# A change to a kernel

A Trainium2 kernel in raw Bass for eight cores. Each change is traced through the code before it is run; then its result is given, and at the end why.

## The inputs

From the reference program:

~~~python
D_MODEL = 1024
BATCH = 2
SEQ = 8192
DEPTH = 1
HEAD_DIM = 64
N_Q_HEADS = D_MODEL // HEAD_DIM
N_KV_HEADS = N_Q_HEADS // 8
GROUP = N_Q_HEADS // N_KV_HEADS
WINDOW = 128
BLOCK = 128
ATTN_WIDTH = N_Q_HEADS * HEAD_DIM
KV_WIDTH = N_KV_HEADS * HEAD_DIM
CONV_WIDTH = D_MODEL
CONV_K = 3
N_BRANCH = 2
D_FF = -(-8 * D_MODEL // (3 * 256)) * 256
IN_WIDTH = ATTN_WIDTH + 2 * KV_WIDTH + 3 * CONV_WIDTH + N_BRANCH * D_MODEL
N_MOD = 6
EPS = 1e-6
kernel_name = "hybrid_swa_sink_shortconv_gated_merge_adaln_block"
def setup_inputs(seed: int = 0) -> dict:
    key = jax.random.key(seed)
    ks = jax.random.split(key, 16)
    f32 = jnp.float32
    nrm = lambda k, shape, s: jax.random.normal(k, shape, f32) * s
    return {
        "x": nrm(ks[0], (BATCH, SEQ, D_MODEL), 1.0),
        "c": nrm(ks[1], (BATCH, D_MODEL), 1.0),
        "w_ada": nrm(ks[2], (DEPTH, D_MODEL, N_MOD * D_MODEL), D_MODEL ** -0.5),
        "b_ada": nrm(ks[3], (DEPTH, N_MOD * D_MODEL), 0.02),
        "g_mix": 1.0 + nrm(ks[4], (DEPTH, D_MODEL), 0.02),
        "w_in": nrm(ks[5], (DEPTH, D_MODEL, IN_WIDTH), D_MODEL ** -0.5),
        "b_in": nrm(ks[6], (DEPTH, IN_WIDTH), 0.02),
        "sinks": nrm(ks[7], (DEPTH, N_Q_HEADS), 0.5),
        "conv_w": nrm(ks[8], (DEPTH, CONV_K, CONV_WIDTH), CONV_K ** -0.5),
        "w_out": nrm(ks[9], (DEPTH, D_MODEL, D_MODEL), D_MODEL ** -0.5),
        "g_ffn": 1.0 + nrm(ks[10], (DEPTH, D_MODEL), 0.02),
        "w_ffn_in": nrm(ks[11], (DEPTH, D_MODEL, 2 * D_FF), D_MODEL ** -0.5),
        "w_ffn_out": nrm(ks[12], (DEPTH, D_FF, D_MODEL), D_FF ** -0.5),
        "g_final": 1.0 + nrm(ks[13], (D_MODEL,), 0.02),
    }
~~~

## The kernel

This version passes the check below. Parts that the changes do not touch are left out, as marked.

~~~python
import contextlib
import numpy as np
import concourse.bass as bass
import concourse.mybir as mybir
from concourse.bass_utils import run_bass_kernel_spmd
F32 = mybir.dt.float32
BF16 = mybir.dt.bfloat16
AF = mybir.ActivationFunctionType
ALU = mybir.AluOpType
AX = mybir.AxisListType
D = 1024
NT = 2048
NTH = NT + 128
DFF = 2816
NFC = 22
FGROUPS = [list(range(0, 8)), list(range(8, 15)), list(range(15, 22))]
NZ = 50
EPS = 1e-6
NCORES = 8
CW = 410
NCST = 163
class Op:
    __slots__ = ("eng", "fns", "deps", "cost", "prio", "dma", "nbytes", "idx", "sem", "value", "need",
# ... lines 24 to 29 stand in the diff
        self.prio = 0.0
        self.sem_prev = {}
    def _touch(self, space, lo, hi):
        segs = self.segs.setdefault(space, [])
# ... lines 34 to 37 left out
        while a < b:
            m = (a + b) // 2
            if segs[m][1] <= lo:
# ... lines 41 to 44 left out
        pos = lo
        new = []
        j = i
        while j < n and segs[j][0] < hi:
            s = segs[j]
            if s[0] > pos:
# ... lines 51 to 53 left out
                pos = s[0]
# ... lines 55 to 57 left out
            if s[1] > hi:
# ... lines 59 to 62 left out
                pos = hi
            else:
                new.append(s)
                out.append(s)
                pos = s[1]
# ... lines 68 to 74 left out
    def op(self, eng, fns, reads=(), writes=(), cost=0.3, dma=None, nbytes=0, prio=None, after=(), lat=0.0):
        o = Op()
        o.eng, o.cost, o.dma, o.nbytes, o.lat = eng, cost, dma, nbytes, lat
        o.fns = fns if isinstance(fns, list) else [fns]
        o.idx = len(self.ops)
        o.prio = self.prio if prio is None else prio
        o.deps = {}
        o.need = False
        for iv in reads:
            for s in self._touch(*iv):
                if s[2] is not None:
                    o.deps[s[2].idx] = "raw"
                s[3].append(o)
        for iv in writes:
            for s in self._touch(*iv):
                if s[2] is not None:
                    o.deps.setdefault(s[2].idx, "waw")
                for rd in s[3]:
                    if rd is not o:
                        o.deps.setdefault(rd.idx, "war")
                s[2] = o
                s[3] = []
        for p in after:
            o.deps.setdefault(p.idx, "raw")
        if dma is not None:
            if dma in self.sem_prev:
                o.deps[self.sem_prev[dma].idx] = "raw"
            self.sem_prev[dma] = o
        o.deps.pop(o.idx, None)
        self.ops.append(o)
        return o
    def schedule(self):
# ... lines 107 to 109 left out
        for o in ops:
            o.left = len(o.deps)
            for d in o.deps:
                ops[d].users.append(o)
        ready = {e: [] for e in self.ENGS}
        for o in ops:
            if o.left == 0:
                o.start = 0.0
                ready[o.eng].append(o)
        free = {e: 0.0 for e in self.ENGS}
        dma_free = 0.0
# ... lines 121 to 133 stand in the diff
            order[e].append(o)
            o.start = t
            free[e] = t + o.cost
            if o.dma is not None:
                begin = max(free[e] + 1.2, dma_free)
                dma_free = begin + o.nbytes / 300e3
                o.end = dma_free + 1.0
            else:
                o.end = free[e]
            done += 1
            for u in o.users:
                kind = u.deps[o.idx]
# ... lines 146 to 158 left out
    def link(self):
# ... lines 160 to 168 left out
        for e in self.ENGS:
            for o in self.order[e]:
                if o.dma is not None:
                    dcnt[o.dma] = dcnt.get(o.dma, 0) + 16
                    o.sem, o.value = o.dma, dcnt[o.dma]
# ... lines 174 to 183 left out
        while len(placed) < total:
            moved = False
            for e in self.ENGS:
                while ptr[e] < len(self.order[e]):
# ... lines 188 to 207 left out
                    waits[o.idx] = ws
# ... lines 209 to 215 left out
    def replay(self, eng, engine, sems):
        for o in self.order[eng]:
            for s, v in self.waits[o.idx].items():
# ... lines 219 to 222 left out
            if o.dma is not None:
                ins.then_inc(sems[o.dma], 16)
            elif o.need:
                ins.then_inc(sems[eng], 1)
class Buf:
    def __init__(self, nc, name, offset, n, dt):
        self.t = nc.alloc_sbuf_tensor_at(name, [128, n], dt, offset=offset)
        self.at, self.n = offset, n
# ... lines 231 to 234 left out
    def iv(self, a=0, b=None):
        b = self.n if b is None else b
        return ("s", self.at + a * self.es, self.at + b * self.es)
def act_us(n, ptr=1):
    return 0.17 + 0.09 * ptr + n * 0.000833
def dve_us(n, rate=1.0, psum=False):
    return (0.21 if psum else 0.17) + n * 0.00104 / rate
def pool_us(n):
    return 0.15 + n * 0.0023
MM = 0.2158
def build_program():
    nc = bass.Bass("TRN2", target_bir_lowering=False)
    P = Prog()
# ... lines 248 to 253 stand in the diff
    wada_d = din("w_ada_l", [6, 128, 8192])
    win_d = din("w_in_l", [NZ, 128, 1024])
    wout_d = din("w_out_l", [8, 128, 1024])
    wfi_d = din("w_fi_l", [2 * NFC, 128, 1024])
    wfo_d = din("w_fo_l", [NFC, 128, 1024])
# ... lines 259 to 261 left out
    A_X = base
    A_H = A_X + 65536
    A_MG = A_H + 34816
    A_K = A_MG + 32768
    A_V = A_K + 4352
    A_WS = A_V + 4352
    A_AT = A_WS + 16384
    A_C = A_AT + 48384
    def buf(name, at, n, dt):
        return Buf(nc, name, at, n, dt)
    X = buf("xres", A_X, 16384, F32)
    H = buf("h", A_H, 8 * NTH, BF16)
    MG = buf("mg", A_MG, 16384, BF16)
    KT = buf("kT", A_K, NTH, BF16)
    VS = buf("vS", A_V, NTH, BF16)
    WS = buf("ws", A_WS, 8192, BF16)
    QT = buf("qT", A_AT, 2048, BF16)
    U = buf("u", A_AT + 4096, 2052, F32)
    CV = buf("cv", A_AT + 12320, 2048, F32)
    TA = buf("ta", A_AT + 20512, 2048, F32)
    CX = buf("cx", A_AT + 28704, 820, F32)
    TG = buf("tg", A_AT + 32000, 1024, F32)
    RD = buf("rden", A_AT + 36096, 512, F32)
# ... lines 285 to 295 stand in the diff
    SQ = buf("sq", A_AT + 28704, 1536, F32)
    ACC = buf("acc", A_AT, 1024, F32)
# ... lines 298 to 315 stand in the diff
    cst_iv = CST.iv()
    es = contextlib.ExitStack()
    with es:
        psum = es.enter_context(nc.psum_tensor("psum", [128, 4096], F32))
        def bank(b, n=1):
            return psum[:, b * 512:(b + n) * 512]
        def pv_(b, n=1):
            return ("p", b, b + n)
        banks = [0, 1, 2, 3]
        rot = [0]
        def nb():
            rot[0] += 1
            return banks[rot[0] % len(banks)]
        def h_iv(col, n):
            return [H.iv(k * NTH + col, k * NTH + col + n) for k in range(8)]
        def hk(k, col, n):
            return H[k * NTH + col, k * NTH + col + n]
# ... lines 333 to 356 stand in the diff
        for co in range(8):
            zsrc[NZ + co] = (wout_d, co)
        zloaded = set()
        def load_z(zi, after=()):
            if zi in zloaded or zi not in zsrc:
                return
            zloaded.add(zi)
            src, i = zsrc[zi]
            s = zi % 8
            P.op("pool", lambda e: e.dma_start(out=WS[s * 1024, (s + 1) * 1024], in_=src[i]),
# ... lines 367 to 376 stand in the diff
        P.op("act", lambda e: e.activation(out=SCF.t[:], in_=cst(O_C, 8), func=AF.Silu), reads=[cst_iv], writes=[SCF.iv()], cost=1.5)
        P.op("dve", lambda e: e.tensor_copy(out=SCB.t[:], in_=SCF.t[:]), reads=[SCF.iv()], writes=[SCB.iv()], cost=0.17)
        P.op("dve", lambda e: e.tensor_copy(out=SCREP.t[:].rearrange("p (k n) -> p k n", k=8),
                                            in_=SCF.t[:].rearrange("p (k o) -> p k o", o=1).to_broadcast([128, 8, 32])),
             reads=[SCF.iv()], writes=[SCREP.iv()], cost=0.5)
        P.op("dve", lambda e: e.tensor_scalar(out=HB.t[:], in0=cst(O_BIN, NZ), scalar1=0.5, scalar2=None, op0=ALU.mult),
             reads=[cst_iv], writes=[HB.iv()], cost=0.2)
        P.op("act", lambda e: e.activation(out=ESINK.t[:], in_=cst(O_SINK, 8), func=AF.Exp), reads=[cst_iv], writes=[ESINK.iv()], cost=1.5)
        def rstd_of(total, n, sd):
            b = nb()
            P.op("pe", [lambda e: e.matmul(bank(b)[:, 0:n], lhsT=ONESF.t[:], rhs=total[0][total[1], total[1] + n], start=True, stop=True)],
                 reads=[ONESF.iv(), total[0].iv(total[1], total[1] + n)], writes=[pv_(b)], cost=4 * n / 2400 + 0.2)
            d, o = sd
            P.op("act", lambda e: e.activation(out=d[o, o + n], in_=bank(b)[:, 0:n], func=AF.Sqrt, bias=EPSC.t[:], scale=1.0 / D),
                 reads=[pv_(b), EPSC.iv()], writes=[d.iv(o, o + n)], cost=act_us(n))
            P.op("dve", lambda e: e.reciprocal(out=d[o + n, o + 2 * n], in_=d[o, o + n]),
                 reads=[d.iv(o, o + n)], writes=[d.iv(o + n, o + 2 * n)], cost=0.1 + n * 0.0066)
        def scaled(src, a, n, rs, hcol, eng):
            d, o = rs
            P.op(eng, lambda e: e.tensor_tensor(out=h3[:, :, hcol:hcol + n], in0=src[a, a + 8 * n].rearrange("p (k t) -> p k t", k=8),
                                                in1=d[o, o + n].rearrange("p (o t) -> p o t", o=1).to_broadcast([128, 8, n]), op=ALU.mult),
                 reads=[src.iv(a, a + 8 * n), d.iv(o, o + n)], writes=h_iv(hcol, n),
                 cost=dve_us(8 * n) if eng == "dve" else pool_us(8 * n))
        def affine(hcol, n, acol, shcol, ivs):
            for k in range(8):
                P.op("dve", lambda e, k=k: e.tensor_scalar(out=hk(k, hcol, n), in0=hk(k, hcol, n), scalar1=acol[:, k:k + 1],
# ... lines 403 to 422 stand in the diff
                P.op("pe", [lambda e, k=k, j=j: e.matmul(bank(b)[:, j:j + 1], lhsT=st[k * 1024 + j * 128, k * 1024 + (j + 1) * 128],
                                                         rhs=SCB[k, k + 1], start=(k == 0 and j == 0), stop=(k == 7 and j == 7),
                                                         skip_group_check=True) for j in range(8)],
                     reads=[st.iv(k * 1024, (k + 1) * 1024), SCB.iv()], writes=[pv_(b)], cost=0.8)
            P.op("dve", lambda e: e.tensor_tensor(out=MODC[v * 8, v * 8 + 8], in0=bank(b)[:, 0:8], in1=cst(O_BADA + 8 * v, 8), op=ALU.add),
                 reads=[pv_(b), cst_iv], writes=[MODC.iv(v * 8, v * 8 + 8)], cost=0.2)
        mods_cols(1, WA[0], 0)
# ... lines 430 to 441 stand in the diff
        def used(zi):
            uses[zi] -= 1
            if uses[zi] == 0:
                load_z(zi + 8)
        def group(zi, col, n):
            s = zi % 8
            b = nb()
            P.op("pe", [lambda e, k=k: e.matmul(bank(b)[:, 0:n], lhsT=WS[s * 1024 + k * 128, s * 1024 + (k + 1) * 128],
                                                rhs=hk(k, col, n), start=(k == 0), stop=(k == 7)) for k in range(8)],
                 reads=[WS.iv(s * 1024, (s + 1) * 1024)] + h_iv(col, n), writes=[pv_(b)], cost=8 * max(n / 2400 + 0.0025, 0.1))
            used(zi)
            return b
        def bias(zi):
            return cst(O_BIN + zi)
        def k_tile(col, n):
# ... lines 457 to 463 stand in the diff
                 reads=[pv_(b), cst_iv], writes=[VT.iv(0, n)], cost=act_us(n))
            m = n // 128
# ... lines 466 to 486 stand in the diff
            P.op("act", lambda e: e.activation(out=TA[512 * t, 512 * t + 512], in_=bank(b), func=AF.Tanh, scale=0.5, bias=HB[z, z + 1]),
                 reads=[pv_(b), HB.iv()], writes=[TA.iv(512 * t, 512 * t + 512)], cost=act_us(512))
        cxn = [0]
        def cx_tile(c, j):
            b = group(ZB(c, CX_), 126 + CW * j, CW)
            o = (cxn[0] % 2) * CW
            P.op("act", lambda e: e.activation(out=CX[o, o + CW], in_=bank(b)[:, 0:CW], func=AF.Identity, bias=bias(ZB(c, CX_))),
                 reads=[pv_(b), cst_iv], writes=[CX.iv(o, o + CW)], cost=act_us(CW))
        def cc_tile(c, j):
            b = group(ZB(c, CC_), 126 + CW * j, CW)
# ... lines 497 to 542 left out
        def scores(c, s):
            fns = []
            ivs = []
            for x, kb in enumerate(kbs(s)):
                lo = 128 if kb < 0 else 0
# ... lines 548 to 588 left out
        def post(c, i):
            b = 6 + i % 2
            ro = (i % 2) * 256
# ... lines 592 to 598 left out
            P.op("dve", lambda e: e.tensor_tensor(out=nr, in0=bank(b)[:, 0:256], in1=rd, op=ALU.mult),
                 reads=[pv_(b), riv], writes=[niv], cost=dve_us(256, 1, True))
            P.op("dve", lambda e: e.scalar_tensor_tensor(out=nr, in0=TA[a, a + 256], scalar=1.0, in1=nr, op0=ALU.add, op1=ALU.mult),
                 reads=[TA.iv(a, a + 256), niv], writes=[niv], cost=dve_us(256))
            if i // 2 in conv_done:
                merge(c, i)
            else:
                pending.append((c, i))
        def merge(c, i):
            a = 256 * i
            no = (i % 3) * 256
            m0 = c * 2048 + a
# ... lines 611 to 617 stand in the diff
                                                         rhs=WA[1][(4 * i + q) * 1024 + hf * 512, (4 * i + q) * 1024 + hf * 512 + 512],
                                                         start=(i == 0), stop=(i == 1), skip_group_check=True, tile_position=(0, 32 * q))
                            for i in range(2) for q in range(4)],
                     reads=[WA[1].iv(), SCREP.iv()], writes=[pv_(b)], cost=0.8)
                P.op("act", lambda e, hf=hf, b=b: e.activation(out=MROW[hf * 512, hf * 512 + 512], in_=bank(b), func=AF.Copy),
                     reads=[pv_(b)], writes=[MROW.iv(hf * 512, hf * 512 + 512)], cost=act_us(512, 0))
            dv = ("d", slot, slot + 1)
            P.op("sp", lambda e: e.dma_start(out=mscr_d[slot], in_=MROW.t[0:128:32, :]), reads=[MROW.iv()], writes=[dv],
                 dma="d_mr", cost=0.1, nbytes=16384)
            mo = slot * 32
            P.op("sp", lambda e: e.dma_start(out=MC4[mo, mo + 32].rearrange("p (q j) -> p q j", q=4),
# ... lines 629 to 643 left out
        pos = [100.0]
        def step_pos(n=1):
            pos[0] += n
            P.prio = pos[0]
        def conv_seq(c, with_first):
            seq = []
            for t in range(4):
                for j in ([0, 1] if t == 0 else [t + 1]):
                    seq.append(lambda j=j: cx_tile(c, j))
                    seq.append(lambda j=j: cc_tile(c, j))
                seq.append(lambda t=t: (taps(c, t), cb_tile(c, t)))
                seq.append(lambda t=t: (gc_tile(c, t), conv_ready(t)))
            return seq
# ... lines 657 to 659 left out
        for c in range(8):
            conv_done.clear()
            if c == 0:
                order_t = [[lambda t=t: k_v(t), lambda t=t: q_tile(0, t), lambda t=t: ga_tile(0, t)] for t in range(4)]
                conv = conv_seq(0, True)
# ... lines 665 to 677 stand in the diff
            n = len(seq)
            first = n - 18
            steps = 0
# ... lines 681 to 686 stand in the diff
                    mods_rows(2 * (c - 1) + 1, (3, 4, 2, 5)[2 * (c - 1) + 1])
                if i >= first and steps < 9 and (i - first) % 2 == 1:
                    attn(c, steps)
                    steps += 1
            while steps < 9:
# ... lines 692 to 694 left out
        def xi(tt, co, lo=0, n=512):
            a = (tt * 8 + co) * 512 + lo
            return a, a + n
        sqn = [0]
        def square_add(tt, co, lo, n, acc, addeng):
# ... lines 700 to 708 left out
            P.op(addeng, lambda e: e.tensor_tensor(out=ACC[acc, acc + n], in0=ACC[acc, acc + n], in1=SQ[o, o + n], op=ALU.add),
                 reads=[ACC.iv(acc, acc + n), SQ.iv(o, o + n)], writes=[ACC.iv(acc, acc + n)],
                 cost=pool_us(n) if addeng == "pool" else dve_us(n))
        def w_out(tt, co):
            zi = NZ + co
            s = zi % 8
            b = nb()
            P.op("pe", [lambda e, c=c: e.matmul(bank(b), lhsT=WS[s * 1024 + c * 128, s * 1024 + (c + 1) * 128],
                                                rhs=MG[c * 2048 + tt * 512, c * 2048 + (tt + 1) * 512], start=(c == 0), stop=(c == 7))
                        for c in range(8)],
                 reads=[WS.iv(s * 1024, (s + 1) * 1024)] + [MG.iv(c * 2048 + tt * 512, c * 2048 + (tt + 1) * 512) for c in range(8)],
                 writes=[pv_(b)], cost=8 * MM)
            a0, a1 = xi(tt, co)
            P.op("dve", lambda e: e.scalar_tensor_tensor(out=X[a0, a1], in0=bank(b), scalar=GA1[co, co + 1], in1=X[a0, a1],
# ... lines 723 to 759 stand in the diff
                 reads=[pv_(bs[0])], writes=[SG.iv(o, o + 512)], cost=act_us(512, 0))
            m0 = jl * 2048 + tt * 512
            P.op("dve", lambda e: e.tensor_tensor(out=MG[m0, m0 + 512], in0=bank(bs[1]), in1=SG[o, o + 512], op=ALU.mult),
                 reads=[pv_(bs[1]), SG.iv(o, o + 512)], writes=[MG.iv(m0, m0 + 512)], cost=dve_us(512, 1, True))
        def ff_out(nj, tt, co, lo, n):
            b = nb()
            P.op("pe", [lambda e, jl=jl: e.matmul(bank(b)[:, 0:n], lhsT=FO[jl * 1024 + co * 128, jl * 1024 + (co + 1) * 128],
                                                  rhs=MG[jl * 2048 + tt * 512 + lo, jl * 2048 + tt * 512 + lo + n],
                                                  start=(jl == 0), stop=(jl == nj - 1)) for jl in range(nj)],
                 reads=[FO.iv(jl * 1024 + co * 128, jl * 1024 + (co + 1) * 128) for jl in range(nj)]
                 + [MG.iv(jl * 2048 + tt * 512 + lo, jl * 2048 + tt * 512 + lo + n) for jl in range(nj)],
# ... lines 771 to 776 left out
        def finish_tile(tt, lo, n, i):
            ro = (i % 2) * 1024
            rstd_of((ACC, (i % 2) * 512), n, (RS, ro))
            for co in range(8):
                a0, a1 = xi(tt, co, lo, n)
                P.op("dve", lambda e, co=co, a0=a0, a1=a1: e.scalar_tensor_tensor(
                        out=X[a0, a1], in0=X[a0, a1], scalar=cst(O_GFIN + co), in1=RS[ro + n, ro + 2 * n], op0=ALU.mult, op1=ALU.mult),
                     reads=[X.iv(a0, a1), RS.iv(ro + n, ro + 2 * n), cst_iv], writes=[X.iv(a0, a1)], cost=dve_us(n))
                if co % 2 == 1:
                    s = f"d_o{co // 2}"
                    src = X[tt * 4096 + (co - 1) * 512, tt * 4096 + (co + 1) * 512].rearrange("p (k t) -> p k t", k=2)[:, :, lo:lo + n]
                    dst = out_d[tt, :, (co - 1) * 512:(co + 1) * 512].rearrange("p (k t) -> p k t", k=2)[:, :, lo:lo + n]
# ... lines 789 to 818 stand in the diff
        sems = {}
        for s in list(Prog.ENGS) + sorted(P.dma_cnt):
            sems[s] = es.enter_context(nc.semaphore("s_" + s))
        block = es.enter_context(nc.Block())
        @block.tensor
        def _(eng):
            P.replay("pe", eng, sems)
        @block.scalar
        def _(eng):
            P.replay("act", eng, sems)
        @block.vector
        def _(eng):
            P.replay("dve", eng, sems)
        @block.gpsimd
        def _(eng):
            P.replay("pool", eng, sems)
        @block.sync
        def _(eng):
            P.replay("sp", eng, sems)
# ... lines 838 to 842 left out
def prepare_inputs(x, c, w_ada, b_ada, g_mix, w_in, b_in, sinks, conv_w, w_out, g_ffn, w_ffn_in, w_ffn_out, g_final):
# ... lines 844 to 853 left out
    w_out = np.asarray(w_out, f32)[0]
# ... lines 855 to 875 left out
    convw_col = np.concatenate([conv_w[k][chan_all].T for k in range(3)], axis=1)
    kk = r[:, None]
    qq = r[None, :]
    cur = (kk <= qq).astype(f32)
    prev = (kk > qq).astype(f32)
    zero = np.zeros((128, 128), f32)
    eye = np.eye(128, dtype=f32)
    in_maps = []
    for i in range(NCORES):
        b, qtr = i // 4, i % 4
        s = qtr * NT
# ... lines 887 to 900 stand in the diff
def kernel(x, c, w_ada, b_ada, g_mix, w_in, b_in, sinks, conv_w, w_out, g_ffn, w_ffn_in, w_ffn_out, g_final):
    in_maps = prepare_inputs(x, c, w_ada, b_ada, g_mix, w_in, b_in, sinks, conv_w, w_out, g_ffn, w_ffn_in, w_ffn_out, g_final)
    if "nc" not in _CACHE:
        _CACHE["nc"] = build_program()[0]
    nc = _CACHE["nc"]
    res = run_bass_kernel_spmd(nc, in_maps, core_ids=list(range(NCORES)))
    out = np.empty((2, 4 * NT, D), np.float32)
    for i in range(NCORES):
        o = res.results[i]["out"].reshape(4, 128, 8, 512)
        out[i // 4, (i % 4) * NT:(i % 4 + 1) * NT] = np.transpose(o, (0, 3, 2, 1)).reshape(NT, D)
    return out
~~~

## The check

Each version is built for the chip and then run in the instruction-level simulator with its race detector on. The run must end, and the outputs must be finite and agree with the reference within bounds. A version can fail by a data race, a semaphore race, a deadlock, NaN or inf, wrong values, a read of memory that it has not written, or a refusal by the build. The simulator fills memory that was never written with NaN and refuses most reads of bytes that still belong to an earlier tile. The race detector takes semaphore waits and drains, with what follows from them, as order. Queue order serves between TensorE's matmuls and transposes, except in the row-tile case below; on another engine it does not order a compute instruction's write after an earlier compute instruction's read, whatever the distance. It also counts as data races, when nothing orders them, two engines on one PSUM bank and 32-partition quadrant, reads included; two matmuls from different row tiles of one tiling mode into one bank and quadrant; and two Pool instructions in which different Q7 cores both read or both write the same 16 partitions, the cores being counted from each operand's start partition. A wait on an engine's compute instruction covers its earlier compute instructions. Most reads of SBUF or PSUM bytes last written under another tensor's name are refused, padding included.

## Change 1, to the kernel above

~~~diff
--- before.py
+++ after.py
@@ -24,6 +24,7 @@
                  "start", "end", "clock", "left", "users", "lat")
 class Prog:
     ENGS = ("pe", "act", "dve", "pool", "sp")
+    WINDOW = 0.25
     def __init__(self):
         self.ops = []
         self.segs = {}
@@ -121,13 +122,23 @@
         order = {e: [] for e in self.ENGS}
         done = 0
         while done < len(ops):
-            best = None
+            first = None
             for e in self.ENGS:
                 f = free[e]
                 for o in ready[e]:
-                    k = (max(f, o.start), o.prio, o.idx)
+                    k = max(f, o.start)
+                    if first is None or k < first[0]:
+                        first = (k, e)
+            e = first[1]
+            lim = first[0] + (0.0 if e == "pe" else self.WINDOW)
+            best = None
+            for o in ready[e]:
+                at = max(free[e], o.start)
+                if at <= lim:
+                    k = (o.prio, o.idx)
                     if best is None or k < best[0]:
-                        best = (k, o)
+                        best = (k, o, at)
+            best = ((best[2],), best[1])
             t, o = best[0][0], best[1]
             e = o.eng
             ready[e].remove(o)
@@ -248,6 +259,7 @@
     def din(name, shape):
         return nc.dram_tensor(name, list(shape), F32, kind="ExternalInput").ap()
     xt_d = din("xt", [4, 128, 4096])
+    xtok_d = din("xtok", [4, 128, 4096])
     xhalo_d = din("xhalo", [128, 1024])
     cst_d = din("cst", [128, NCST])
     msk_d = din("msk", [128, 1024])
@@ -285,11 +297,10 @@
     NR = buf("nrm", A_AT + 38144, 768, F32)
     PT = buf("pT", A_AT + 41216, 3072, BF16)
     VT = buf("vT", A_AT + 47360, 512, BF16)
-    SQA = buf("sqA", A_AT + 12320, 4096, F32)
-    SQB = buf("sqB", A_AT + 28704, 4096, F32)
     XH = buf("xh", A_AT, 1024, F32)
-    SQH = buf("sqH", A_AT + 4096, 1024, F32)
-    SQC = buf("sqC", A_MG + 16384, 4096, F32)
+    XN0 = buf("xn0", A_AT + 12320, 4096, BF16)
+    XNH = buf("xnH", A_AT + 20512, 1024, BF16)
+    XN = buf("xn", A_MG + 4096, 4096, BF16)
     WA = [buf("wadaA", A_MG, 8192, BF16), buf("wadaB", A_MG + 16384, 8192, BF16)]
     MROW = buf("mrow", A_MG + 12288, 1024, F32)
     FS = buf("fws", A_AT + 12320, 8192, BF16)
@@ -298,18 +309,21 @@
     RS = buf("rs", A_AT + 4096, 2048, F32)
     SG = buf("sg", A_AT + 41216, 1536, BF16)
     FO = buf("fwo", A_WS, 8192, BF16)
+    F2 = buf("fws2", A_K, 4096, BF16)
+    F3 = buf("fws3", A_AT + 34848, 2048, BF16)
     at = A_C
     places = {}
-    for name, n, dt in (("cst", NCST, F32), ("mask", 1024, BF16), ("onesf", 128, F32), ("onesb", 64, BF16),
+    for name, n, dt in (("cst", NCST, F32), ("mask", 896, BF16), ("onesf", 128, F32), ("onesb", 64, BF16),
                         ("scf", 8, F32), ("scb", 8, BF16), ("screp", 256, BF16), ("esink", 8, F32), ("hb", NZ, F32),
                         ("modc", 48, F32), ("a1", 8, F32), ("a2", 8, F32), ("ga1", 8, F32), ("eps", 1, F32),
-                        ("mc4", 128, F32)):
+                        ("mc4", 128, F32), ("ss", 20, F32), ("rstd", 20, F32), ("ident", 128, BF16)):
         places[name] = buf(name, at, n, dt)
         at += (n * (4 if dt == F32 else 2) + 31) // 32 * 32
     assert at <= 229344, at
     CST, MASK, ONESF, ONESB = places["cst"], places["mask"], places["onesf"], places["onesb"]
     SCF, SCB, SCREP, ESINK, HB = places["scf"], places["scb"], places["screp"], places["esink"], places["hb"]
     MODC, A1, A2, GA1, EPSC, MC4 = places["modc"], places["a1"], places["a2"], places["ga1"], places["eps"], places["mc4"]
+    SS, RSTD, IDENT = places["ss"], places["rstd"], places["ident"]
     O_C, O_BADA, O_GMIX, O_GFFN, O_GFIN, O_BIN, O_SINK, O_CONV, O_FLAG = 0, 8, 56, 64, 72, 80, 130, 138, 162
     def cst(o, n=1):
         return CST[o, o + n]
@@ -333,24 +347,25 @@
         h3 = H.t[:].rearrange("p (k t) -> p k t", k=8)
         P.prio = 0
         P.op("sp", lambda e: e.dma_start(out=CST.t[:], in_=cst_d), writes=[cst_iv], dma="d_cst", cost=0.1, nbytes=83000)
-        P.op("pool", lambda e: e.dma_start(out=MASK.t[:], in_=msk_d), writes=[MASK.iv()], dma="d_msk", cost=0.6, nbytes=524288)
-        P.op("sp", lambda e: e.dma_start(out=XH.t[:], in_=xhalo_d), writes=[XH.iv()], dma="d_xh", cost=0.1, nbytes=524288)
-        def load_x(tt, after=()):
+        P.op("pool", lambda e: e.dma_start(out=IDENT.t[:], in_=msk_d[:, 896:1024]), writes=[IDENT.iv()], dma="d_id", cost=0.6, nbytes=65536)
+        def load_x(tt, src, after=()):
+            last = None
             for q in range(2):
                 a = tt * 4096 + q * 2048
-                P.op("sp", lambda e, a=a, q=q: e.dma_start(out=X[a, a + 2048], in_=xt_d[tt, :, q * 2048:(q + 1) * 2048]),
+                last = P.op("sp", lambda e, a=a, q=q: e.dma_start(out=X[a, a + 2048], in_=src[tt, :, q * 2048:(q + 1) * 2048]),
                      writes=[X.iv(a, a + 2048)], dma=f"d_x{tt}{q}", cost=0.1, nbytes=1048576, after=after)
-        load_x(0)
-        load_x(1)
-        def load_wada(v, st, parts=4):
+            return last
+        load_x(0, xtok_d)
+        P.op("sp", lambda e: e.dma_start(out=XH.t[:], in_=xhalo_d), writes=[XH.iv()], dma="d_xh", cost=0.1, nbytes=524288)
+        def load_wada(v, st, parts=4, after=()):
             w = 8192 // parts
-            last = None
+            out = []
             for q in range(parts):
-                last = P.op("pool", lambda e, q=q: e.dma_start(out=st[q * w, (q + 1) * w], in_=wada_d[v, :, q * w:(q + 1) * w]),
-                            writes=[st.iv(q * w, (q + 1) * w)], dma=f"d_wa{st.at}_{q}", cost=0.7, nbytes=4194304 // parts)
-            return last
+                out.append(P.op("pool", lambda e, q=q: e.dma_start(out=st[q * w, (q + 1) * w], in_=wada_d[v, :, q * w:(q + 1) * w]),
+                                writes=[st.iv(q * w, (q + 1) * w)], dma=f"d_wa{st.at}_{q}", cost=0.7, nbytes=4194304 // parts, after=after))
+            return out
         load_wada(1, WA[0])
-        last_wa = load_wada(0, WA[1])
+        wa_parts = load_wada(0, WA[1])
         zsrc = {}
         for zi in range(NZ):
             zsrc[zi] = (win_d, zi)
@@ -367,10 +382,13 @@
                  writes=[WS.iv(s * 1024, (s + 1) * 1024)], dma=f"d_ws{s}", cost=0.6, nbytes=524288, after=after)
         for zi in range(4):
             load_z(zi)
-        load_x(2, after=(last_wa,))
+        x1 = load_x(1, xtok_d, after=(wa_parts[1],))
         for zi in range(4, 8):
-            load_z(zi)
-        load_x(3, after=(last_wa,))
+            load_z(zi, after=(x1,))
+        P.op("pool", lambda e: e.dma_start(out=MASK.t[:], in_=msk_d[:, 0:896]), writes=[MASK.iv()], dma="d_msk", cost=0.6, nbytes=458752,
+             after=(x1,))
+        x2 = load_x(2, xtok_d, after=(x1,))
+        load_x(3, xtok_d, after=(x2,))
         P.op("dve", lambda e: e.memset(EPSC.t[:], EPS), writes=[EPSC.iv()], cost=0.1)
         P.op("dve", lambda e: e.memset(ONESF.t[:], 1.0), writes=[ONESF.iv()], cost=0.2)
         P.op("dve", lambda e: e.memset(ONESB.t[:], 1.0), writes=[ONESB.iv()], cost=0.2)
@@ -403,20 +421,59 @@
                                                            scalar2=shcol[:, k:k + 1], op0=ALU.mult, op1=ALU.add),
                      reads=ivs + [H.iv(k * NTH + hcol, k * NTH + hcol + n)], writes=[H.iv(k * NTH + hcol, k * NTH + hcol + n)],
                      cost=dve_us(n, 4))
-        def prep(src, a, n, sq, sumeng, muleng, hcol):
-            for q in range(2):
-                w = 4 * n
-                P.op("act", lambda e, q=q, w=w: e.activation(out=sq[q * w, (q + 1) * w], in_=src[a + q * w, a + (q + 1) * w], func=AF.Square),
-                     reads=[src.iv(a + q * w, a + (q + 1) * w)], writes=[sq.iv(q * w, (q + 1) * w)], cost=act_us(w, 0))
-            w = 4 * n
-            while w >= n:
-                P.op(sumeng, lambda e, w=w: e.tensor_tensor(out=sq[0, w], in0=sq[0, w], in1=sq[w, 2 * w], op=ALU.add),
-                     reads=[sq.iv(0, 2 * w)], writes=[sq.iv(0, w)], cost=dve_us(w) if sumeng == "dve" else pool_us(w))
-                w //= 2
-            rstd_of((sq, 0), n, (sq, n))
-            scaled(src, a, n, (sq, 2 * n), hcol, muleng)
-        prep(XH, 0, 128, SQH, "dve", "dve", 0)
-        prep(X, 0, 512, SQA, "dve", "dve", 128)
+        def stats(src, a, nblk, s0, out):
+            for i in range(nblk):
+                P.op("act", lambda e, i=i: e.activation(out=out[i * 1024, (i + 1) * 1024], in_=src[a + i * 1024, a + (i + 1) * 1024],
+                                                        func=AF.Square, accum_out=SS[s0 + i, s0 + i + 1]),
+                     reads=[src.iv(a + i * 1024, a + (i + 1) * 1024)], writes=[out.iv(i * 1024, (i + 1) * 1024), SS.iv(s0 + i, s0 + i + 1)],
+                     cost=1.24)
+        def roots(s0, n):
+            P.op("act", lambda e: e.activation(out=RSTD[s0, s0 + n], in_=SS[s0, s0 + n], func=AF.Sqrt, bias=EPSC.t[:], scale=1.0 / D),
+                 reads=[SS.iv(s0, s0 + n), EPSC.iv()], writes=[RSTD.iv(s0, s0 + n)], cost=1.6)
+            P.op("dve", lambda e: e.reciprocal(out=RSTD[s0, s0 + n], in_=RSTD[s0, s0 + n]),
+                 reads=[RSTD.iv(s0, s0 + n)], writes=[RSTD.iv(s0, s0 + n)], cost=0.16)
+        def scale(src, a, nblk, s0, out, engs):
+            for i in range(nblk):
+                io = dict(reads=[src.iv(a + i * 1024, a + (i + 1) * 1024), RSTD.iv(s0 + i, s0 + i + 1)],
+                          writes=[out.iv(i * 1024, (i + 1) * 1024)])
+                if engs[i] == "act":
+                    P.op("act", lambda e, i=i: e.activation(out=out[i * 1024, (i + 1) * 1024], in_=src[a + i * 1024, a + (i + 1) * 1024],
+                                                            func=AF.Copy, scale=RSTD[s0 + i, s0 + i + 1]), cost=1.15, **io)
+                else:
+                    P.op("dve", lambda e, i=i: e.tensor_scalar(out=out[i * 1024, (i + 1) * 1024], in0=src[a + i * 1024, a + (i + 1) * 1024],
+                                                               scalar1=RSTD[s0 + i, s0 + i + 1], scalar2=None, op0=ALU.mult), cost=0.75, **io)
+        def turn(xn, nblk, hcol, bks, engs):
+            n = nblk * 128
+            per = 1024 // n
+            for g in range(8 // per):
+                b = bks[g] if bks else nb()
+                tp = bank(b).bitcast(BF16)
+                P.op("pe", [lambda e, j=j, i=i, g=g, tp=tp: e.transpose(tp[:, j * n + i * 128:j * n + (i + 1) * 128],
+                                                                 xn[i * 1024 + (g * per + j) * 128, i * 1024 + (g * per + j + 1) * 128],
+                                                                 IDENT.t[:]) for j in range(per) for i in range(nblk)],
+                     reads=[xn.iv(), IDENT.iv()], writes=[pv_(b)], cost=0.105 * per * nblk)
+                for j in range(per):
+                    k = g * per + j
+                    io = dict(reads=[pv_(b), A1.iv(), MODC.iv(0, 8)], writes=[H.iv(k * NTH + hcol, k * NTH + hcol + n)])
+                    src = tp[:, j * n:(j + 1) * n]
+                    if engs[k % len(engs)] == "act":
+                        P.op("act", lambda e, k=k, src=src: e.activation(out=hk(k, hcol, n), in_=src, func=AF.Identity,
+                                                                         bias=MODC[k, k + 1], scale=A1[k, k + 1]), cost=act_us(n), **io)
+                    else:
+                        P.op("dve", lambda e, k=k, src=src: e.tensor_scalar(out=hk(k, hcol, n), in0=src, scalar1=A1[k, k + 1],
+                                                                            scalar2=MODC[k, k + 1], op0=ALU.mult, op1=ALU.add),
+                             cost=dve_us(n, 1, True), **io)
+        def prep(tt):
+            stats(X, tt * 4096, 4, 1 + 4 * tt, XN)
+            roots(1 + 4 * tt, 4)
+            scale(X, tt * 4096, 4, 1 + 4 * tt, XN, ("act", "dve", "act", "dve"))
+        def turned(tt):
+            turn(XN, 4, 128 + 512 * tt, None, ("dve",))
+        stats(X, 0, 4, 1, XN0)
+        stats(XH, 0, 1, 0, XNH)
+        roots(0, 5)
+        scale(X, 0, 4, 1, XN0, ("dve", "act", "dve", "dve"))
+        scale(XH, 0, 1, 0, XNH, ("act",))
         def mods_cols(v, st, half):
             b = nb()
             for k in range(8):
@@ -430,12 +487,8 @@
         P.op("dve", lambda e: e.scalar_tensor_tensor(out=A1.t[:], in0=MODC[8, 16], scalar=1.0, in1=cst(O_GMIX, 8), op0=ALU.add, op1=ALU.mult),
              reads=[MODC.iv(8, 16), cst_iv], writes=[A1.iv()], cost=0.2)
         mods_cols(0, WA[1], 0)
-        sh1 = MODC[0, 8]
-        iv1 = [A1.iv(), MODC.iv(0, 8)]
-        affine(0, 128, A1.t, sh1, iv1)
-        affine(128, 512, A1.t, sh1, iv1)
-        prep(X, 4096, 512, SQB, "pool", "dve", 640)
-        affine(640, 512, A1.t, sh1, iv1)
+        turn(XN0, 4, 128, (4, 5, 6, 7), ("dve", "act"))
+        turn(XNH, 1, 0, None, ("act", "dve"))
         uses = {zi: 4 for zi in range(NZ + 8)}
         for zi in [0, 1] + [2 + 6 * c + which for c in range(8) for which in (2, 3)]:
             uses[zi] = 5
@@ -457,7 +510,7 @@
             b = group(0, col, n)
             P.op("act", lambda e: e.activation(out=KT[col, col + n], in_=bank(b)[:, 0:n], func=AF.Identity, bias=bias(0)),
                  reads=[pv_(b), cst_iv], writes=[KT.iv(col, col + n)], cost=act_us(n))
-        ident = MASK[896, 1024]
+        ident = IDENT.t[:]
         def v_tile(col, n):
             b = group(1, col, n)
             P.op("act", lambda e: e.activation(out=VT[0, n], in_=bank(b)[:, 0:n], func=AF.Identity, bias=bias(1)),
@@ -466,21 +519,20 @@
             b2 = nb()
             tp = bank(b2).bitcast(BF16)
             P.op("pe", [lambda e, i=i: e.transpose(tp[:, i * 128:(i + 1) * 128], VT[i * 128, (i + 1) * 128], ident) for i in range(m)],
-                 reads=[VT.iv(0, n), MASK.iv()], writes=[pv_(b2)], cost=0.1 * m)
+                 reads=[VT.iv(0, n), IDENT.iv()], writes=[pv_(b2)], cost=0.1 * m)
             P.op("dve", lambda e: e.tensor_copy(out=VS[col, col + n], in_=tp[:, 0:n]), reads=[pv_(b2)], writes=[VS.iv(col, col + n)],
                  cost=dve_us(n, 1, True))
-        k_tile(0, 128)
-        v_tile(0, 128)
         def k_v(tt):
             k_tile(128 + 512 * tt, 512)
             v_tile(128 + 512 * tt, 512)
         def ZB(c, which):
             return 2 + 6 * c + which
         Q_, GA_, CX_, CC_, CB_, GC_ = range(6)
+        marks = []
         def q_tile(c, t):
             b = group(ZB(c, Q_), 128 + 512 * t, 512)
-            P.op("act", lambda e: e.activation(out=QT[512 * t, 512 * t + 512], in_=bank(b), func=AF.Identity, bias=bias(ZB(c, Q_))),
-                 reads=[pv_(b), cst_iv], writes=[QT.iv(512 * t, 512 * t + 512)], cost=act_us(512))
+            marks.append(P.op("act", lambda e: e.activation(out=QT[512 * t, 512 * t + 512], in_=bank(b), func=AF.Identity, bias=bias(ZB(c, Q_))),
+                 reads=[pv_(b), cst_iv], writes=[QT.iv(512 * t, 512 * t + 512)], cost=act_us(512)))
         def ga_tile(c, t):
             b = group(ZB(c, GA_), 128 + 512 * t, 512)
             z = ZB(c, GA_)
@@ -611,7 +663,7 @@
             P.op("pool", lambda e: e.tensor_tensor(out=MG[m0, m0 + 256], in0=NR[no, no + 256], in1=CV[a, a + 256], op=ALU.add),
                  reads=[NR.iv(no, no + 256), CV.iv(a, a + 256)], writes=[MG.iv(m0, m0 + 256)], cost=pool_us(256))
         def mods_rows(slot, v):
-            load_wada(v, WA[1], 2)
+            load_wada(v, WA[1], 2, after=(marks[-1],))
             for hf in range(2):
                 b = nb()
                 P.op("pe", [lambda e, i=i, q=q, b=b, hf=hf: e.matmul(bank(b)[32 * q:32 * q + 32, :], lhsT=SCREP[(4 * i + q) * 32, (4 * i + q + 1) * 32],
@@ -665,13 +717,16 @@
                 cut = [0, 6, 10, 14, 18]
                 seq = []
                 for t in range(4):
-                    if t in (2, 3):
-                        seq.append(lambda t=t: (prep(X, t * 4096, 512, SQC, "pool", "pool", 128 + 512 * t),
-                                                affine(128 + 512 * t, 512, A1.t, sh1, iv1)))
+                    if t < 3:
+                        seq.append(lambda t=t: prep(t + 1))
                     seq += order_t[t]
                     if t == 0:
-                        continue
-                    seq += conv[cut[t - 1]:cut[t]]
+                        seq.append(lambda: (k_tile(0, 128), v_tile(0, 128)))
+                        seq += conv[0:2]
+                    if t < 3:
+                        seq.append(lambda t=t: turned(t + 1))
+                    if t > 0:
+                        seq += conv[max(2, cut[t - 1]):cut[t]]
                 seq += conv[cut[3]:cut[4]]
             else:
                 seq = [lambda t=t: q_tile(c, t) for t in range(4)] + [lambda t=t: ga_tile(c, t) for t in range(4)] + conv_seq(c, False)
@@ -681,6 +736,8 @@
             for i, f in enumerate(seq):
                 step_pos()
                 f()
+                if c == 3 and i < 4:
+                    load_x(i, xt_d, after=(marks[-1],))
                 if c in (1, 2) and i == 2:
                     mods_rows(2 * (c - 1), (3, 4, 2, 5)[2 * (c - 1)])
                 if c in (1, 2) and i == 14:
@@ -723,37 +780,43 @@
                                                          op0=ALU.mult, op1=ALU.add),
                  reads=[pv_(b), GA1.iv(), X.iv(a0, a1)], writes=[X.iv(a0, a1)], cost=dve_us(512, 1, True))
             square_add(tt, co, 0, 512, (tt % 2) * 512, "pool")
-        for tt in range(4):
-            for co in range(8):
-                step_pos()
-                w_out(tt, co)
+        def second_norm(tt):
             ro = (tt % 2) * 1024
             rstd_of((ACC, (tt % 2) * 512), 512, (RS, ro))
-            scaled(X, tt * 4096, 512, (RS, ro + 512), 128 + 512 * tt, "dve")
+            P.prio = pos[0] + 9
+            for k in range(8):
+                a = tt * 4096 + k * 512
+                P.op("dve", lambda e, a=a, k=k: e.tensor_tensor(out=hk(k, 128 + 512 * tt, 512), in0=X[a, a + 512], in1=RS[ro + 512, ro + 1024], op=ALU.mult),
+                     reads=[X.iv(a, a + 512), RS.iv(ro + 512, ro + 1024)], writes=[H.iv(k * NTH + 128 + 512 * tt, k * NTH + 640 + 512 * tt)],
+                     cost=dve_us(512))
             affine(128 + 512 * tt, 512, A2.t, MODC[24, 32], [A2.iv(), MODC.iv(24, 32)])
-        banks[:] = [4, 5, 6, 7, 0, 1, 2, 3]
-        rot[0] = -1
         floaded = set()
         sgn = [0]
+        def fslot(zi):
+            if zi < LASTZ + 8:
+                return FS, zi % 8 * 1024
+            i = zi - LASTZ - 8
+            return (F2, i * 1024) if i < 4 else (F3, (i - 4) * 1024)
+        LASTZ = 2 * FGROUPS[2][0]
         def load_f(zi):
             if zi in floaded or zi >= 2 * NFC:
                 return
             floaded.add(zi)
-            s = zi % 8
-            P.op("pool", lambda e: e.dma_start(out=FS[s * 1024, (s + 1) * 1024], in_=wfi_d[zi]),
-                 writes=[FS.iv(s * 1024, (s + 1) * 1024)], dma=f"d_fs{s}", cost=0.6, nbytes=524288)
+            w, o = fslot(zi)
+            P.op("pool", lambda e: e.dma_start(out=w[o, o + 1024], in_=wfi_d[zi]),
+                 writes=[w.iv(o, o + 1024)], dma=f"d_f{w.at}_{o}", cost=0.6, nbytes=524288)
         def load_fo(jl, j):
             P.op("pool", lambda e: e.dma_start(out=FO[jl * 1024, (jl + 1) * 1024], in_=wfo_d[j]),
                  writes=[FO.iv(jl * 1024, (jl + 1) * 1024)], dma=f"d_fo{jl}", cost=0.6, nbytes=524288)
         def ff_in(j, jl, tt):
             bs = []
             for z in (2 * j, 2 * j + 1):
-                s = z % 8
+                w, wo = fslot(z)
                 b = nb()
                 bs.append(b)
-                P.op("pe", [lambda e, k=k, s=s, b=b: e.matmul(bank(b), lhsT=FS[s * 1024 + k * 128, s * 1024 + (k + 1) * 128],
-                                                              rhs=hk(k, 128 + tt * 512, 512), start=(k == 0), stop=(k == 7)) for k in range(8)],
-                     reads=[FS.iv(s * 1024, (s + 1) * 1024)] + h_iv(128 + tt * 512, 512), writes=[pv_(b)], cost=8 * MM)
+                P.op("pe", [lambda e, k=k, w=w, wo=wo, b=b: e.matmul(bank(b), lhsT=w[wo + k * 128, wo + (k + 1) * 128],
+                                                                     rhs=hk(k, 128 + tt * 512, 512), start=(k == 0), stop=(k == 7)) for k in range(8)],
+                     reads=[w.iv(wo, wo + 1024)] + h_iv(128 + tt * 512, 512), writes=[pv_(b)], cost=8 * MM)
             o = (sgn[0] % 3) * 512
             sgn[0] += 1
             P.op("act", lambda e: e.activation(out=SG[o, o + 512], in_=bank(bs[0]), func=AF.Silu),
@@ -789,30 +852,49 @@
                     P.op("sp", lambda e, src=src, dst=dst: e.dma_start(out=dst, in_=src),
                          reads=[X.iv(*xi(tt, co - 1, lo, n)), X.iv(*xi(tt, co, lo, n))], writes=[("o", tt * 100 + co * 10 + lo // 256, tt * 100 + co * 10 + lo // 256 + 1)],
                          dma=s, cost=0.1, nbytes=n * 1024)
+        banks[:] = [4, 5, 6, 7, 0, 1, 2, 3]
+        rot[0] = -1
+        for z in range(6):
+            load_f(z)
+        for what, tt in (("w", 0), ("w", 1), ("w", 2), ("f", 0), ("w", 3), ("f", 1), ("f", 2), ("f", 3)):
+            if what == "w":
+                for co in range(8):
+                    step_pos()
+                    w_out(tt, co)
+                second_norm(tt)
+            else:
+                for j in range(3):
+                    step_pos(2)
+                    ff_in(j, j, tt)
         for G, js in enumerate(FGROUPS):
             last = G == len(FGROUPS) - 1
             nj = len(js)
-            blocks = [js[0:3]] + [[j] for j in js[3:]] if G == 0 else [[j] for j in js]
-            for bi, blk in enumerate(blocks):
-                for j in blk:
+            if last:
+                for j in js:
                     load_f(2 * j)
                     load_f(2 * j + 1)
-                nxt = js[js.index(blk[-1]) + 1:][:1] or ([FGROUPS[G + 1][0]] if not last else [])
-                for tt in range(4):
-                    for j in blk:
+            else:
+                for j in js[3 if G == 0 else 0:]:
+                    load_f(2 * j)
+                    load_f(2 * j + 1)
+                    for tt in range(4):
                         step_pos(2)
                         ff_in(j, js.index(j), tt)
-                if bi == 0:
-                    for jl, j in enumerate(js):
-                        load_fo(jl, j)
+            for jl, j in enumerate(js):
+                load_fo(jl, j)
             tiles = [(tt, 0, 512) for tt in range(4)] if not last else [(0, 0, 512), (1, 0, 512), (2, 0, 512), (3, 0, 256), (3, 256, 256)]
             for i, (tt, lo, n) in enumerate(tiles):
+                if last and lo == 0:
+                    for jl, j in enumerate(js):
+                        step_pos(2)
+                        ff_in(j, jl, tt)
                 for co in range(8):
                     step_pos()
                     ff_out(nj, tt, co, lo, n)
                     if last:
                         square_add(tt, co, lo, n, (i % 2) * 512, "pool" if i < len(tiles) - 1 else "dve")
                 if last:
+                    P.prio = pos[0] + (6 if i < len(tiles) - 2 else 3)
                     finish_tile(tt, lo, n, i)
         P.schedule()
         P.link()
@@ -887,14 +969,15 @@
         first = qtr == 0
         xs = x[b, s:s + NT].reshape(4, 512, 8, 128)
         xt = np.ascontiguousarray(np.transpose(xs, (0, 3, 2, 1)).reshape(4, 128, 4096))
+        xtok = np.ascontiguousarray(np.transpose(x[b, s:s + NT].reshape(4, 4, 128, 1024), (0, 2, 1, 3)).reshape(4, 128, 4096))
         xhalo = np.zeros((128, 1024), f32)
         if not first:
-            xhalo = np.ascontiguousarray(np.transpose(x[b, s - 128:s].reshape(128, 8, 128), (2, 1, 0)).reshape(128, 1024))
+            xhalo = np.ascontiguousarray(x[b, s - 128:s])
         flag = np.full((128, 1), 0.0 if first else 1.0, f32)
         cst = np.concatenate([_col(c[b], 8), _col(b_ada, 48), _col(g_mix, 8), _col(g_ffn, 8), _col(g_final, 8), b_in[cols].T,
                               sink_col, convw_col, flag], axis=1)
         msk = np.concatenate([cur, prev, cur, prev, zero if first else prev, cur, prev, eye], axis=1)
-        in_maps.append(dict(xt=xt, xhalo=xhalo, cst=np.ascontiguousarray(cst.astype(f32)), msk=np.ascontiguousarray(msk),
+        in_maps.append(dict(xt=xt, xtok=xtok, xhalo=xhalo, cst=np.ascontiguousarray(cst.astype(f32)), msk=np.ascontiguousarray(msk),
                             w_ada_l=w_ada_l, w_in_l=w_in_l, w_out_l=w_out_l, w_fi_l=w_fi_l, w_fo_l=w_fo_l))
     return in_maps
 _CACHE = {}
~~~

### Trace

1. Hunks in order.
 - `Prog.WINDOW` and `schedule`: picks the engine with the earliest start, then by priority within 0.25 (0 for pe).
 - `xtok_d`: a new token-major input.
 - Buffers: SQA, SQB, SQH and SQC go. `XN0`, `XNH`, `XN`, `F2`, `F3`, `SS`, `RSTD` and `IDENT` come. MASK shrinks to 896.
 - Loads: `d_id` is new, `load_x` takes a source, and MASK and x loads are chained by `after`.
 - `prep`/`affine` on channel-major x are replaced by `stats`, `roots`, `scale` and `turn` (transposes into banks 4..7 or `nb()`).
 - `v_tile` uses IDENT; `marks` collects q ops.
 - `mods_rows` loads after a mark, the c == 0 sequence changes, and c == 3 reloads X from `xt_d`.
 - `second_norm`, `fslot`, and a new w_out/ff_in order, with the last FFN group run per tile.
 - Host arrays `xtok` and `xhalo`.

2. Scheduler. Can `best` stay None? The op that set `first` has start equal to `first[0]`, which is at most `lim`, so one candidate always exists. Ops enter `ready` only at `left == 0`, so every engine order remains a topological order of the deps and no cycle arises. `t = best[0][0]` receives the third field through the rebuilt tuple.

3. Space. Old constants: 672+2048+512+128+32+32+512+32+224+192+32+32+32+32+512 = 5024 bytes. New: mask 1792 (-256), ss 96, rstd 96, ident 256, giving 5216. `A_C` is base + 206592, so the end is base + 211808 against 229344. That leaves room for a base up to 17536. The line that sets base is left out. Growth is 192 bytes, too small to carry a verdict.

4. Overlays. XN0 spans A_AT+12320..20512 and XNH 20512..22560, clear of XH at 0..4096. XN spans A_MG+4096..12288: inside WA[0] (read by `mods_cols(1, ...)` earlier in program order), below MROW at 12288, and above the c = 0 merge bytes 0..4096. F2 is 8192 bytes inside K+V (8704). F3 spans 34848..38944, beginning where SQ ends (28704+6144) and ending before SG at 41216. `Buf.iv` uses byte addresses, so `_touch` records WAR and WAW across names.

5. Are names written before they are read? `stats` writes SS through `accum_out` and `out` as scratch; `roots(0, 5)` reads SS 0..4, which are XH's 0 and X's 1..4. `scale` rewrites all of XN0 and XNH before `turn` reads them. IDENT is loaded from `msk_d[:, 896:1024]`, where `eye` is the eighth block. The seven mask blocks fill 896 columns exactly.

6. Values. xtok partition p, block i holds token tt*512+i*128+p. In `turn` with nblk = 4: n = 512, per = 2, g = 0..3; transpose (j, i) puts channels of k = 2g+j at columns j*512+i*128, the last ending at 1024 bf16, one 2 KiB bank. Column order equals token order. For XNH: n = 128, per = 8, one group, k = 0..7 in a single bank. A1 and MODC are per channel, so scale and shift on PSUM are the same arithmetic as before. The halo zeros give sqrt(EPS), which is finite.

7. Who reads those banks? `turn(XN0, 4, 128, (4, 5, 6, 7), ("dve", "act"))` chooses by `engs[k % len(engs)]`.
 - g = 0, bank 4: k = 0 goes to dve on tp[:, 0:512], k = 1 to act on tp[:, 512:1024].
 - g = 1, bank 5: k = 2 dve, k = 3 act.
 - g = 3, bank 7: k = 6 dve, k = 7 act.
 Both operands cover 128 partitions, hence all four quadrants of the same bank.

8. Is a dependency recorded between those two reads? Each has `reads=[pv_(b), A1.iv(), MODC.iv(0, 8)]`. In `op`, the read loop adds only `o.deps[s[2].idx] = "raw"` for the segment's writer and then `s[3].append(o)`. Readers enter deps only in the writes loop. Their writes are H intervals for k = 0 and k = 1, disjoint by NTH columns. So both depend on the same transpose op, on the A1 op and on the MODC op, but not on each other.

9. Could an indirect wait order them? The act read of k = 1 waits on pe and on the dve ops that made A1 and MODC; both are inputs of the k = 0 dve read as well, so they precede it. The dve read of k = 0 waits on pe and needs no act result later than the XN0/XNH scaling. A later bank's transposes wait for earlier users of that bank, not for the readers of bank 4. No chain runs from k = 0's completion to k = 1, or back. Parts of `link` are left out; the printed dependency model holds no read-read edge that it could turn into a wait.

10. `turn(XNH, 1, 0, None, ("act", "dve"))` is denser: eight reads of one bank, even k on act, odd k on dve, all released by one transpose op. The Trainium skill's PSUM page says ScalarE and VectorE on one bank and 32-partition quadrant collide even when both only read, at disjoint columns too; the check counts it likewise. Did the older printed code do this? `ff_in` reads `bs[0]` on act and `bs[1]` on dve, separate banks, and `affine` read only SBUF. This sharing is new. `turned` passes `("dve",)` and is clean.

11. Remaining places. The reload at c == 3 writes X after the `stats`/`scale` reads by WAR, and `sem_prev` chains the d_x semaphores. `fslot` maps z = 30..37 to FS slots 6,7,0..5, z = 38..41 to F2 and 42,43 to F3, so 14 blocks are live without overlap. In the mixed order, f(0) writes MG at tt = 0 while w_out(3) reads tt = 3 only. The last group's ff_in runs once per tt because of `lo == 0`. `k_tile(0, 128)` moved after `turn`, and conv[0:2] needs columns 126..536, all in the halo and tile 0.

12. Weighing. Space, values, overlays and reload order close. The missing edge between the dve and act reads of banks 4..7 and of the halo bank follows from the dependency code on any schedule. A build refusal of a new operand form has no printed support. The forecast is a data race by PSUM bank conflict.

Verdict before the run: it fails with a data race (chance of passing: 4 in 100).

### Result

The version failed with a data race.

~~~text
PsumBankConflict: PSUM bank conflict (core 0): DVE READ(psum) and the earlier Activation READ(psum) both use PSUM bank 4, partitions 0-31, and nothing orders them: the earlier instruction is Activation instruction #11 and engine DVE is only synchronized with Activation instructions through #10.
Prior Instruction I-6339 : ACT Activation out=[dt.bfloat16@h_44_set+2304:[[17408, 128], [1, 512]]] in=[dt.bfloat16@psum_set+4608:[[8192, 128], [1, 512]], dt.float32@modc_83_set+1:[[48, 128], [1, 1]], dt.float32@a1_84_set+1:[[8, 128], [1, 1]], 0] func=ActivationFunctionType.Identity  update:S[s_act]++1
Current Instruction I-7464 : DVE TensorScalarPtr out=[dt.bfloat16@h_44_set+128:[[17408, 128], [1, 512]]] in=[dt.bfloat16@psum_set+4096:[[8192, 128], [1, 512]], dt.float32@a1_84_set:[[8, 128], [1, 1]], dt.float32@modc_83_set:[[48, 128], [1, 1]]] op0=AluOpType.mult reverse0=False op1=AluOpType.add reverse1=False apply_transpose=False is_tensor_scalar_addr=False is_scalar_tensor_tensor=False is_tensor_tensor_scan=False negate_second_output=False  update:S[s_dve]++1
~~~

## Trying a fix

Step 7 found this fault and step 8 its missing edge: the Activation read at psum+4608 is k = 1, the DVE read at psum+4096 is k = 0, both bank 4; DVE is synchronized only through Activation #10, one short of #11. Step 10's halo bank has the same slip. Each bank needs one reading engine.

~~~diff
--- before.py
+++ after.py
@@ -457,5 +457,5 @@
                     io = dict(reads=[pv_(b), A1.iv(), MODC.iv(0, 8)], writes=[H.iv(k * NTH + hcol, k * NTH + hcol + n)])
                     src = tp[:, j * n:(j + 1) * n]
-                    if engs[k % len(engs)] == "act":
+                    if engs[g % len(engs)] == "act":
                         P.op("act", lambda e, k=k, src=src: e.activation(out=hk(k, hcol, n), in_=src, func=AF.Identity,
                                                                          bias=MODC[k, k + 1], scale=A1[k, k + 1]), cost=act_us(n), **io)
~~~

Choosing by g gives banks 4 and 6 to dve, 5 and 7 to act, and the halo bank to act alone, so no transposed bank has two reading engines. The next write of each bank still waits for all its recorded readers. Operands, values and space stay the same. What remains is a second fault that the early stop hid, in the reordered schedule, the left-out attention code or the new overlays; the printed dependencies show none. Chance of passing: 80 in 100.

The patched version passed the check.

The run confirms that one reading engine per bank ends the report, and that no second fault was hidden behind it in the simulator; the patched version was not run on a chip. The patch cures the fault. The split between engines stays for the four banks of `XN0`, now by group. It gives up the split inside a bank, so all eight halo reads go to act. One reading engine per bank is one remedy and not a need: a wait that orders the two engines' reads would also meet the rule.

## Why change 1 failed

The deciding rule, on the Trainium skill's PSUM page and in the check, is that two engines may not use one bank and 32-partition quadrant unordered, reads included. Before the change, `affine` worked in SBUF and the only PSUM read of `prep` was the Activation read in `rstd_of`, so neither gave one bank two reading engines with nothing between their reads. On a chip the harm comes when the reads overlap: the PSUM page reports a collision error and mostly wrong data for ScalarE reading against VectorE reading.

The trace in hindsight. The forecast was right. Step 8 decided it, by showing that the read loop records only the writer, and step 7 had found the exact pair. Step 9 rested partly on the left-out lines of `link`; the message settles that no wait orders the pair. Step 3 left the base open; the version ran in the simulator, so the build accepted the space.

Step 10 named a second sharing, the halo bank of `turn(XNH, 1, 0, None, ("act", "dve"))`. The message does not reach it. The patched version does not have it, since the only group there is g = 0.

To carry over. When work on one PSUM bank is split between the Vector and Scalar engines, check that either one engine at a time uses each bank and 32-partition quadrant, with a wait between the two, or the choice of engine is made per bank. Do not count on a dependency tracker to order two reads when it derives its edges from reads and writes only where one of the two ops writes.
